# A change to a kernel

A Trainium2 kernel in raw Bass. Each change is traced through the code before it is run; then its result is given, and at the end why.

## The inputs

From the reference program:

~~~python
D_MODEL = 1024
BATCH = 1
SEQ = 512
DEPTH = 2
DEC_BATCH = 1
DEC_SEQ = 32
PAST_LEN = 256
CHUNK = 64
D_MIX = D_MODEL
D_POOL = D_MIX // 4
POOL_WINDOWS = (2, 4, 8, 16)
POOL_GROUP = D_POOL // len(POOL_WINDOWS)
POOL_HIST = max(POOL_WINDOWS) - 1
D_CONF = (D_MIX - D_POOL) // 2
CONF_WIDTH = 31
D_SC = D_MIX - D_POOL - D_CONF
SC_WIDTH = 3
D_IN = D_POOL + 2 * D_CONF + 3 * D_SC
PEER_HEADS = 8
PEER_NKEYS = 128
PEER_EXPERTS = PEER_NKEYS * PEER_NKEYS
PEER_TOPK = 16
PEER_DKEY = 128
PEER_DHALF = PEER_DKEY // 2
PEER_BLOCK = 128
EPS = 1e-6
kernel_name = 'hybrid_pool_conformer_shortconv_peer_step'
_drawn_inputs = setup_inputs
def setup_inputs(seed: int = 0) -> dict:
    key = jax.random.key(seed)
    ks = jax.random.split(key, 24)
    def nrm(k, shape, scale):
        return jax.random.normal(k, shape, jnp.float32) * scale
    return {
        'x_prompt': nrm(ks[0], (BATCH, SEQ, D_MODEL), 1.0),
        'x_sample': nrm(ks[1], (DEC_BATCH, DEC_SEQ, D_MODEL), 1.0),
        'state_pool': nrm(ks[2], (DEPTH, DEC_BATCH, POOL_HIST, D_POOL), 1.0),
        'state_dwconv': nrm(ks[3], (DEPTH, DEC_BATCH, CONF_WIDTH - 1, D_CONF), 0.5),
        'state_shortconv': nrm(ks[4], (DEPTH, DEC_BATCH, SC_WIDTH - 1, D_SC), 1.0),
        'g_mix': 1.0 + nrm(ks[5], (DEPTH, D_MODEL), 0.02),
        'w_in': nrm(ks[6], (DEPTH, D_MODEL, D_IN), D_MODEL ** -0.5),
        'w_pool': nrm(ks[7], (DEPTH, len(POOL_WINDOWS), POOL_GROUP, POOL_GROUP), POOL_GROUP ** -0.5),
        'pool_scale': 1.0 + nrm(ks[8], (DEPTH, D_POOL), 0.02),
        'w_dw': nrm(ks[9], (DEPTH, CONF_WIDTH, D_CONF), CONF_WIDTH ** -0.5),
        'b_dw': nrm(ks[10], (DEPTH, D_CONF), 0.02),
        'ln_g': 1.0 + nrm(ks[11], (DEPTH, D_CONF), 0.02),
        'ln_b': nrm(ks[12], (DEPTH, D_CONF), 0.02),
        'w_sc': nrm(ks[13], (DEPTH, SC_WIDTH, D_SC), SC_WIDTH ** -0.5),
        'w_out': nrm(ks[14], (DEPTH, D_MIX, D_MODEL), D_MIX ** -0.5),
        'g_ffn': 1.0 + nrm(ks[15], (DEPTH, D_MODEL), 0.02),
        'w_q': nrm(ks[16], (DEPTH, D_MODEL, PEER_HEADS * PEER_DKEY), D_MODEL ** -0.5),
        'sub_keys': nrm(ks[17], (DEPTH, PEER_HEADS, 2, PEER_NKEYS, PEER_DHALF), PEER_DHALF ** -0.5),
        'expert_u': nrm(ks[18], (DEPTH, PEER_EXPERTS, D_MODEL), D_MODEL ** -0.5),
        'expert_v': nrm(ks[19], (DEPTH, PEER_EXPERTS, D_MODEL), PEER_HEADS ** -0.5),
        'g_final': 1.0 + nrm(ks[20], (D_MODEL,), 0.02),
    }
def setup_inputs(seed=0):
    import zlib
    import numpy as np
    out = dict(_drawn_inputs(seed))
    spreads = {}
    factors = {'ln_b': 2.804, 'g_final': 2.953}
    for name, (base, spread) in spreads.items():
        noise = np.random.default_rng([zlib.crc32(name.encode()), seed]).standard_normal(out[name].shape)
        drawn = base * np.exp(spread * noise) if base else spread * noise
        out[name] = __import__('jax').numpy.asarray(drawn.astype(out[name].dtype))
    for name, factor in factors.items():
        out[name] = (out[name] * factor).astype(out[name].dtype)
    return out
~~~

## The kernel

This version passes the check below. Parts that the changes do not touch are left out, as marked.

~~~python
import math
from contextlib import ExitStack
import concourse.bass as bass
from concourse import mybir
ALU = mybir.AluOpType
ACT = mybir.ActivationFunctionType
AX = mybir.AxisListType
F32 = mybir.dt.float32
U32 = mybir.dt.uint32
I32 = mybir.dt.int32
P = 128
RING = 13
GROUP = 8
TICKS = 42
EPS = 1e-6
LOWEST = -3.0e38
NORM, NORM_ROWS, TURN_X, HT_SET, PROJ_A, PROJ_B, GATE_SIGMOID, HISTORY, GLU = 0, 1, 2, 3, 4, 6, 6, 6, 7
CONV, PROJ_C, POOLING, SH_COPY, POOL_MIX, POOL_KEEP, SHORT, MEAN, CENTRE = 8, 8, 9, 9, 10, 11, 12, 12, 13
OUT_A, OUT_B, SQUARE, VAR, SCALE, SILU, REPEAT, OUT_C, STATES, X1 = 13, 14, 14, 15, 16, 17, 18, 18, 19, 19
STD2, NORM2, TURN_X1, HT2_SET, QUERY, SCORES, ROUTE, FINISH, LOAD_X = 20, 21, 22, 23, 24, 26, 27, 39, 24
# ... lines 21 to 40 left out
def build(nc, A, O):
    DEPTH, D = A["g_mix"].shape
    SEQ, LS = A["x_prompt"].shape[1], A["x_sample"].shape[1]
    DP, DC, DSC = A["state_pool"].shape[3], A["state_dwconv"].shape[3], A["state_shortconv"].shape[3]
    HP, HC, HS = A["state_pool"].shape[2], A["state_dwconv"].shape[2], A["state_shortconv"].shape[2]
    NE = A["expert_u"].shape[1]
    HEADS, NK, DH = A["sub_keys"].shape[1], A["sub_keys"].shape[3], A["sub_keys"].shape[4]
    TOPK = 16
    KPICK = HEADS * TOPK
    DC8 = D // P
    CP, CC, CS = DP // P, DC // P, DSC // P
    D_IN = DP + 2 * DC + 3 * DSC
    WINDOWS = (2, 4, 8, 16)
    TILES = SEQ // P + 1
    ITEMS = len(ORDER)
    COPIES = P // LS
    SPICK = KPICK // COPIES
# ... lines 58 to 69 left out
        return COPIES if is_sample(m) else 1
    def outputs_state(m):
        return ORDER[m][1] >= TILES - 2
    def state_count(m):
# ... lines 74 to 79 stand in the diff
        if not t0 <= tick < t1:
            return range(0)
        whole = sum(weight[t0:t1])
        return range(*(lo + math.floor((hi - lo) * sum(weight[t0:t]) / whole + 1e-9) for t in (tick, tick + 1)))
# ... lines 84 to 90 left out
        both = [((i + 0.5) / len(part), p, key) for p, part in enumerate((some, others)) for i, key in enumerate(part)]
        return [key for _, _, key in sorted(both)]
    FETCHES = [key for n in range(ITEMS + 1) for tick in range(TICKS) for key in merged(u_at(n, tick), v_at(n, tick))]
    AT = {key: i for i, key in enumerate(FETCHES)}
    assert len(AT) == sum(picks(v) + width(v) for v in range(ITEMS))
    def landed(engine, key):
        engine.wait_ge(s_row[AT[key] % RING], 16 * (AT[key] // RING + 1))
# ... lines 98 to 105 left out
    GROUPS = [(v, g) for v in range(ITEMS) for g in range(width(v) // GROUP)]
    def groups_at(n, tick):
        after = v_at(n, tick + 1) if tick + 1 < TICKS else v_at(n + 1, 0)
# ... lines 109 to 125 left out
    with ExitStack() as ctx:
# ... lines 127 to 130 left out
        def sem(name):
            return ctx.enter_context(nc.semaphore(name))
        w_in = sb("w_in_sb", [P, DC8, D_IN])
        w_out = sb("w_out_sb", [P, DC8, D])
        w_q = sb("w_q_sb", [P, DC8, D])
        keys = sb("keys", [P, HEADS, NK])
        rows = sb("rows", [P, RING, D])
        xb = sb("x_mix", [P, D])
        x_out = sb("x_out", [P, D])
        hT = sb("hT", [P, DC8, P])
# ... lines 141 to 143 left out
        zbuf = sb("zbuf", [P, CC, HC + P])
        ubuf = sb("ubuf", [P, CP, HP + P])
# ... lines 146 to 155 left out
        ident = sb("ident", [P, P])
# ... lines 157 to 160 left out
        chan = sb("chan", [P, DEPTH, CC, HC + 1 + 3 + HS + 1])
        gain = sb("gain", [P, DEPTH, 2 * DC8 + CP])
# ... lines 163 to 167 left out
        keys_1 = nc.dram_tensor("keys_1", [P, HEADS * NK], F32).ap()
        NCH = HC + 1 + 3 + HS + 1
        TAP, BIAS, LNG, LNB, STAP = 0, HC + 1, HC + 2, HC + 3, HC + 4
        upper = work[:, 0:1024]
        zc = work[:, 0:384].rearrange("p (c t) -> p c t", c=CC)
        sig = work[:, 384:768].rearrange("p (c t) -> p c t", c=CC)
        lnstd = work[:, 384:512]
        win_a = work[:, 384:384 + CP * (HP + P)].rearrange("p (c t) -> p c t", c=CP)
        win_b = work[:, 672:672 + CP * (HP + P)].rearrange("p (c t) -> p c t", c=CP)
# ... lines 177 to 182 stand in the diff
        tv = work[:, 1024:1088].rearrange("p (h q k) -> p h q k", h=2, q=2)
        ti = work[:, 1088:1152].bitcast(U32).rearrange("p (h q k) -> p h q k", h=2, q=2)
        tif = work[:, 1152:1216].rearrange("p (h q k) -> p h q k", h=2, q=2)
# ... lines 186 to 190 left out
        psA, psB, psH, acc = ps("psA"), ps("psB"), ps("psH"), ps("acc")
        def tri(ap):
            return ap.rearrange("p (c t) -> p c t", t=P)
        p_u, p_val, p_gate = tri(psB[:, 0:256]), tri(psB[:, 256:640]), tri(psB[:, 640:1024])
        p_sh, p_sb = tri(psA[:, 0:384]), tri(psA[:, 384:768])
# ... lines 196 to 201 stand in the diff
        STATE_CHUNKS = [(ubuf, c, HP) for c in range(CP)] + [(zbuf, c, HC) for c in range(CC)] + \
# ... lines 203 to 209 stand in the diff
        s_wpz = sem("w_pool_cleared")
        s_wp = sem("w_pool_loaded")
        s_kld = sem("keys_loaded")
        s_ktT = sem("keys_turned")
        s_kset = sem("keys_set")
        s_k1 = sem("second_keys_copied")
        s_k1st = sem("second_keys_stored")
        s_k1ld = sem("second_keys_loaded")
        s_win = [sem(f"w_in_loaded_{j}") for j in range(4)]
        s_wout = sem("w_out_loaded")
        s_wq = sem("w_q_loaded")
        s_pA = sem("first_projection_made")
# ... lines 222 to 224 left out
        s_qry = sem("queries_made")
        s_sc2 = sem("last_scores_made")
# ... lines 227 to 234 left out
        s_hT = sem("hT_set")
        s_sig = sem("gate_sigmoid")
        s_z = sem("glu_set")
# ... lines 238 to 247 left out
        s_yp = sem("yT_pool_set")
        s_yb = sem("yT_conf_set")
        s_yc = sem("yT_short_set")
# ... lines 251 to 260 left out
        s_hT2 = sem("ffn_hT_set")
        s_h = sem("h_turned_back")
        s_qT = sem("queries_copied")
        s_sc = sem("first_scores_made")
# ... lines 265 to 282 left out
        dve_step = sem("dve_step")
# ... lines 284 to 288 left out
        def x_source(m):
# ... lines 290 to 293 left out
            return A["x_prompt"][0, m * P:(m + 1) * P, :]
        def x_loads(m):
            return 16 * sum(loads(i) for i in range(m + 1))
        def final_column(v):
            return 4 + 2 * (5, 6, 7, 8, 9).index(v)
        @block.sync
# ... lines 300 to 314 stand in the diff
                                 A["w_in"][l, 2 * j * P:(2 * j + 2) * P, :].rearrange("(c p) n -> p c n", p=P))\
                        .then_inc(s_win[j], 16)
            def load_w_out(l):
                sp.dma_start(w_out[:, :, :], A["w_out"][l].rearrange("(c p) n -> p c n", p=P)).then_inc(s_wout, 16)
            def load_w_q(l):
                sp.dma_start(w_q[:, :, :], A["w_q"][l].rearrange("(c p) n -> p c n", p=P)).then_inc(s_wq, 16)
            def load_keys():
                for l in range(DEPTH):
                    sp.dma_start(rows[:, 2 + l, :].rearrange("p (h q d) -> p h q d", h=HEADS, q=2),
                                 A["sub_keys"][l].rearrange("h q n d -> n h q d")).then_inc(s_kld, 16)
            def load_w_pool(l):
                sp.wait_ge(s_wpz, 1)
                for g in range(len(WINDOWS)):
                    r = 64 * (g % 2)
                    sp.dma_start(w_pool[r:r + 64, g // 2, r:r + 64], A["w_pool"][l, g]).then_inc(s_wp, 16)
# ... lines 330 to 338 left out
            def load_states(m):
                l = layer(m)
                sp.wait_ge(s_idsT, m)
                sp.dma_start(upper[0:HP, 0:DP], A["state_pool"][l, 0]).then_inc(s_hst, 16)
                sp.dma_start(upper[0:HC, DP:DP + DC], A["state_dwconv"][l, 0]).then_inc(s_hst, 16)
                sp.dma_start(upper[0:HS, DP + DC:D], A["state_shortconv"][l, 0]).then_inc(s_hst, 16)
            def store_states(m):
                l, o = layer(m), "sample" if is_sample(m) else "prompt"
                sp.wait_ge(s_nsc, state_count(m))
                sp.dma_start(O["new_pool_" + o][l, 0], upper[0:HP, 0:DP]).then_inc(s_nso, 16)
                sp.dma_start(O["new_dwconv_" + o][l, 0], upper[0:HC, DP:DP + DC]).then_inc(s_nso, 16)
                sp.dma_start(O["new_shortconv_" + o][l, 0], upper[0:HS, DP + DC:D]).then_inc(s_nso, 16)
# ... lines 351 to 359 stand in the diff
                    sp.wait_ge(s_x1, m + 1)
# ... lines 361 to 366 stand in the diff
                        sp.wait_ge(s_xost, 16 * i)
                    else:
                        sp.wait_ge(s_k1st, 16)
                    sp.wait_ge(s_xst, 16 * (v + 1))
                    sp.dma_start(x_out[0:width(v), :], x_mid[rows_of(v), :]).then_inc(s_xo, 16)
                for i, v in sums_at(n, tick):
                    if X_PLAN[i][0] == "sum":
                        sp.wait_ge(s_yend, v + 1)
                        sp.dma_start(x_mid[rows_of(v), :], x_out[0:width(v), :]).then_inc(s_xost, 16)
                for i, v in norms_at(n, tick):
                    sp.wait_ge(s_fin, NORMS.index(v) + 1)
                    k = ORDER[v][1]
                    dst = O["y_sample"][0] if is_sample(v) else O["y_prompt"][0, k * P:(k + 1) * P, :]
                    sp.dma_start(dst, x_out[0:width(v), :]).then_inc(s_xost, 16)
                if n == SWITCH:
                    before = sum(layer(m) == 0 for m in range(ITEMS))
                    if tick == SWITCH_W_IN:
                        sp.wait_ge(s_pC, before)
                        load_w_in(1)
                        sp.wait_ge(s_ya, before)
                        load_w_pool(1)
                    if tick == SWITCH_W_OUT:
# ... lines 389 to 395 stand in the diff
                        sp.dma_start(keys[:, :, :].rearrange("p h n -> p (h n)"), keys_1).then_inc(s_k1ld, 16)
                if (n, tick) == (ITEMS - 1, 1):
                    sp.wait_ge(s_xst, 16 * ITEMS)
                    sp.wait_ge(s_xn2, ITEMS)
                    sp.dma_start(xb[:, :], A["g_final"].rearrange("(a d) -> a d", a=1).partition_broadcast(P))\
# ... lines 401 to 407 stand in the diff
            load_w_q(0)
            for tick in range(TICKS):
                mixer(0, tick)
            for n in range(ITEMS + 2):
                for tick in range(TICKS):
# ... lines 413 to 419 left out
        def _(pool):
            nc.gpsimd.memset(w_pool[:, :, :], 0.0).then_inc(s_wpz, 1)
            nc.gpsimd.memset(ident[:, :], 0.0).then_inc(s_const, 1)
# ... lines 423 to 426 left out
            for at, (kind, m, i) in enumerate(FETCHES):
                j = at % RING
                if kind == "u":
                    if is_sample(m) and i == 0:
                        pool.wait_ge(s_ids, 4 * m + 4)
                    elif i % SPICK == 0:
                        pool.wait_ge(s_ids, 4 * m + i // SPICK + 1)
                    table, index = eu, ids[:, i:i + 1]
                else:
                    if i == 0:
# ... lines 437 to 442 stand in the diff
                                             in_offset=bass.IndirectOffsetOnAxis(ap=index, axis=0))\
                    .then_inc(s_row[j], 16)
        @block.scalar
        def _(act):
            steps = [0]
            def step(ins):
                ins.then_inc(act_step, 1)
                steps[0] += 1
            def settle():
                act.wait_ge(act_step, steps[0])
            def rms_std(src, junk, out, n, done):
                step(nc.scalar.activation(junk, src, ACT.Square, accum_out=stat[0:n, out:out + 1]))
                settle()
                nc.scalar.activation(stat[0:n, out + 1:out + 2], stat[0:n, out:out + 1], ACT.Sqrt,
                                     bias=eps[0:n, :], scale=1.0 / D).then_inc(done, 1)
            def norm_rows(m, col, inverted, done):
# ... lines 459 to 461 left out
                nc.scalar.activation(xn, xb[:, :], ACT.Copy, scale=stat[:, col + 1:col + 2]).then_inc(done, 1)
            def keep_keys():
                act.wait_ge(s_ktT, 1)
                nc.scalar.copy(keys[:, :, :].rearrange("p h n -> p (h n)"), acc[:, :]).then_inc(s_kset, 1)
                nc.scalar.copy(x_out[:, :], psH[:, :]).then_inc(s_k1, 1)
            def mixer(m, tick):
                l = layer(m)
# ... lines 469 to 477 stand in the diff
                    norm_rows(m, 0, s_inv1, s_xn)
                if tick == GATE_SIGMOID:
                    act.wait_ge(s_pA, m + 1)
                    nc.scalar.activation(sig[:, :, 0:L], p_gate[:, :, 0:L], ACT.Sigmoid).then_inc(s_sig, 1)
                if tick == SH_COPY:
                    act.wait_ge(s_pC, m + 1)
                    nc.scalar.copy(shc[:, :, 0:L], p_sh[:, :, 0:L]).then_inc(s_sh, 1)
                if tick == POOL_KEEP:
                    act.wait_ge(s_ya, m + 1)
                    for c in range(CP):
                        step(nc.scalar.activation(yT[:, c, 0:L], p_ya[:, c, 0:L], ACT.Copy,
                                                  scale=gain[:, l, 2 * DC8 + c:2 * DC8 + c + 1]))
# ... lines 490 to 497 stand in the diff
                    act.wait_ge(s_var, m + 1)
                    nc.scalar.activation(lnstd[:, 0:L], p_var[:, 0:L], ACT.Sqrt, bias=eps[:, :],
                                         scale=1.0 / DC).then_inc(s_lstd, 1)
                if tick == SILU:
                    act.wait_ge(s_xhat, m + 1)
                    for c in range(CC):
                        step(nc.scalar.activation(yT[:, CP + c, 0:L], zc[:, c, 0:L], ACT.Silu,
                                                  bias=chan[:, l, c, LNB:LNB + 1], scale=chan[:, l, c, LNG:LNG + 1]))
                    settle()
                    act.sem_inc(s_yb, 1)
                if tick == STD2:
                    act.wait_ge(s_x1, m + 1)
                    rms_std(xb[:, :], psA[:, :], 2, P, s_std2)
# ... lines 511 to 517 stand in the diff
                        nc.scalar.copy(qT[:, 4 * q:4 * q + 4, :], tri(psB[:, 512 * q:512 * q + 512]))\
                            .then_inc(s_qT, 1)
                if tick == FINISH:
                    act.wait_ge(s_e, m + 1)
# ... lines 522 to 526 left out
            def keep_coefficients(n):
                act.wait_ge(s_cturn, n + 1)
                nc.scalar.copy(coefT[:, n % 2, 0:width(n)], psH[:, 0:width(n)]).then_inc(s_cT, 1)
            def lay_out(v, g):
                k = GROUPS.index((v, g))
                act.wait_ge(s_cT, v + 1)
                if k >= 2:
                    u, before = GROUPS[k - 2]
                    done(act, ("v", u, GROUP * (before + 1) - 1))
                dst, src = laid[:, k % 2 * GROUP:(k % 2 + 1) * GROUP], coefT[:, v % 2, :]
                if is_sample(v):
                    src = src[:, g * GROUP:(g + 1) * GROUP]
                else:
                    dst = dst.rearrange("p (b a) -> p b a", a=4)
                    src = src.rearrange("p (a b) -> p b a", a=4)[:, g * GROUP // 4:(g + 1) * GROUP // 4, :]
                nc.scalar.copy(dst, src).then_inc(s_strip, 1)
            def final_std(i, v):
                n = width(v)
                if X_PLAN[i][0] == "both":
                    act.wait_ge(s_yend, v + 1)
# ... lines 547 to 555 stand in the diff
                        gelu_of(v)
                    for v in ended(n, tick, TURN):
                        keep_coefficients(v)
                    for i, v in norms_at(n, tick):
                        final_std(i, v)
                    if n + 1 < ITEMS:
                        mixer(n + 1, tick)
                    for v, g in groups_at(n, tick):
                        lay_out(v, g)
        @block.tensor
        def _(pe):
            def turn(out, in_, n=P):
# ... lines 568 to 585 stand in the diff
                last.then_inc(s_ktT, 1)
            def project_out(m, c, start, stop):
                pe.wait_ge(s_wout, 16 * (layer(m) + 1))
                for half in (0, 512):
                    last = nc.tensor.matmul(psA[:, half:half + 512], yT[:, c, :], w_out[:, c, half:half + 512],
                                            start=start, stop=stop)
                if stop:
                    last.then_inc(s_mix, 1)
            def project(m, dst, first, k):
                pe.wait_ge(s_win[k // 2], 16 * (layer(m) + 1))
                for c in range(DC8):
                    o = first + c * P
                    last = nc.tensor.matmul(dst[:, c * P:c * P + width(m)], w_in[:, k, o:o + P], hT[:, k, 0:width(m)],
                                            start=k == 0 and c % 4 == 0, stop=k == DC8 - 1, skip_group_check=True)
                return last
            def mixer(m, tick):
                l = layer(m)
                L = width(m)
                if tick == NORM:
                    if is_sample(m):
                        pe.wait_ge(s_hst, 48 * samples(m))
                        for i, (_, _, n) in enumerate(STATE_CHUNKS):
                            last = turn(psB[:, i * 32:i * 32 + n], upper[0:n, i * P:(i + 1) * P], n)
# ... lines 609 to 618 left out
                for first, dst, o, made in ((PROJ_A, psB, 0, s_pA), (PROJ_B, psA, D, s_pB)):
                    if tick in (first, first + 1):
                        for k in range(4 * (tick - first), 4 * (tick - first) + 4):
                            last = project(m, dst, o, k)
                            if k < DC8 - 1:
                                yield
                        if tick == first + 1:
                            last.then_inc(made, 1)
                if tick == PROJ_C:
                    pe.wait_ge(s_z, m + 1)
                    for k in range(DC8):
                        last = nc.tensor.matmul(p_sc2[:, 0, 0:L], w_in[:, k, 2 * D:D_IN], hT[:, k, 0:L],
                                                start=k == 0, stop=k == DC8 - 1)
                    last.then_inc(s_pC, 1)
                if tick == POOL_MIX:
                    pe.wait_ge(s_wp, 16 * (l + 1) * len(WINDOWS))
                    pe.wait_ge(s_pd, m + 1)
                    for c in range(CP):
                        last = nc.tensor.matmul(p_ya[:, c, 0:L], w_pool[:, c, :], pdif[:, c, 0:L],
# ... lines 638 to 645 stand in the diff
                        last = nc.tensor.matmul(p_mean[:, 0:L], ones[:, :], zc[:, c, 0:L],
                                                start=c == 0, stop=c == CC - 1)
                    last.then_inc(s_mean, 1)
                if tick == OUT_A:
                    pe.wait_ge(s_yc, m + 1)
                    project_out(m, 0, True, False)
# ... lines 652 to 657 left out
                if tick == VAR:
                    pe.wait_ge(s_sq, m + 1)
                    for c in range(CC):
                        last = nc.tensor.matmul(p_var[:, 0:L], ones[:, :], sig[:, c, 0:L],
                                                start=c == 0, stop=c == CC - 1)
                    last.then_inc(s_var, 1)
# ... lines 664 to 680 left out
                if tick == TURN_X1:
# ... lines 682 to 684 left out
                    for c in range(DC8):
                        last = turn(psB[:, c * P:(c + 1) * P], xn[:, c * P:(c + 1) * P])
                    last.then_inc(s_t2, 1)
                if tick in (QUERY, QUERY + 1):
                    if tick == QUERY:
                        pe.wait_ge(s_hT2, m + 1)
                        pe.wait_ge(s_wq, 16 * (l + 1))
                    for k in range(4 * (tick - QUERY), 4 * (tick - QUERY) + 4):
                        for h in range(HEADS):
                            last = nc.tensor.matmul(psB[:, h * P:(h + 1) * P], w_q[:, k, h * P:(h + 1) * P], hT[:, k, :],
                                                    start=k == 0 and h % 4 == 0, stop=k == DC8 - 1,
                                                    skip_group_check=True)
                        if k < DC8 - 1:
                            yield
                    if tick == QUERY + 1:
                        last.then_inc(s_qry, 1)
                if tick == SCORES:
                    if l == 0:
                        pe.wait_ge(s_kset, 1)
                    else:
# ... lines 705 to 711 stand in the diff
                                o = 512 * half + NK * (h % 4)
                                last = nc.tensor.matmul(dst[:, o:o + NK], qT[r, h, :], keys[r, h, :],
                                                        start=True, stop=True)
                        last.then_inc(made, 1)
                if tick == FINISH:
                    pe.wait_ge(s_idf, m + 1)
                    turn(psA[:, 0:L], idf[0:L, :], L).then_inc(s_iT, 1)
            def turn_h(n):
                if n:
                    pe.wait_ge(s_cT, n)
                pe.wait_ge(s_hT2, n + 1)
                for c in range(DC8):
                    last = turn(psH[:, c * P:(c + 1) * P], hT[:, c, :])
                last.then_inc(s_h, 1)
            def turn_coefficients(n):
                pe.wait_ge(s_coef, n + 1)
                if is_sample(n):
                    for q in range(COPIES):
                        r = slice(q * LS, (q + 1) * LS)
                        last = nc.tensor.matmul(psH[r, 0:LS], coef[r, 0:SPICK], ident[r, r], start=True, stop=True)
                else:
                    last = turn(psH[:, 0:P], coef[:, :])
                last.then_inc(s_cturn, 1)
            def add_tokens(some):
                for half in (0, 512):
                    for _, v, i in some:
                        at = AT["v", v, i]
# ... lines 739 to 746 left out
                        first = (k % 2 * GROUP + i % GROUP + 1) * LS - 1 - b
                        last = nc.tensor.matmul(acc[LS * a:LS * (a + 1), half:half + 512], strip[:, first:first + LS],
                                                rows[:, at % RING, half:half + 512], start=b == 0, stop=b == LS - 1,
# ... lines 750 to 762 stand in the diff
                        turn_coefficients(v)
                    if tick == TURN_H and n + 1 < ITEMS:
                        turn_h(n + 1)
                    tokens = v_at(n, tick)
                    some = 2 if u_at(n, tick) else 4
# ... lines 768 to 775 left out
        def _(dve):
            steps = [0]
            def step(ins):
                ins.then_inc(dve_step, 1)
                steps[0] += 1
            def settle(back=0):
                if steps[0] > back:
                    dve.wait_ge(dve_step, steps[0] - back)
# ... lines 784 to 786 left out
            def consts():
# ... lines 788 to 791 left out
                dve.sem_inc(s_ones, 1)
                dve.wait_ge(s_const, 3)
                chain(nc.vector.tensor_copy(iota_f[:, :], iota_i[:, :]))
                for g, w in enumerate(WINDOWS):
                    r = slice(64 * (g % 2), 64 * (g % 2) + 64)
                    step(nc.vector.tensor_scalar(rcnt[r, g // 2, :], iota_f[r, 0:TOPK], 1.0, float(w),
# ... lines 798 to 812 stand in the diff
                return nc.vector.tensor_tensor(
                    hT[:, :, :], ps_src[:, :].rearrange("p (c t) -> p c t", t=P),
# ... lines 815 to 827 stand in the diff
                        else:
                            step(nc.vector.scalar_tensor_tensor(out=zc[:, c, 0:L], in0=z, scalar=w,
                                                                in1=zc[:, c, 0:L], op0=ALU.mult, op1=ALU.add))
            def histories(m):
                for buf, h in ((zbuf, HC), (ubuf, HP), (mbuf, HS)):
                    if first_tile(m):
                        chain(nc.vector.memset(buf[:, :, 0:h], 0.0))
                    elif not is_sample(m):
                        chain(nc.vector.tensor_copy(buf[:, :, 0:h], buf[:, :, P:P + h]))
                yield
            def pool_windows(m):
                L = width(m)
# ... lines 840 to 891 left out
            def top16(some):
                back = len(some) - 1
                n = 512 // len(some)
                rest = [left[:, i * n:i * n + values.shape[-1]] for i, (values, _, _) in enumerate(some)]
                for values, out_v, _ in some:
                    step(nc.vector.max(out_v[:, 0:8], values))
                for values, out_v, out_i in some:
                    settle(back)
                    step(nc.vector.max_index(out_i[:, 0:8], out_v[:, 0:8], values))
                yield
                for (values, out_v, _), r in zip(some, rest):
                    step(nc.vector.match_replace(r, out_v[:, 0:8], values, LOWEST))
                yield
                for (_, out_v, _), r in zip(some, rest):
                    settle(back)
                    step(nc.vector.max(out_v[:, 8:16], r))
                for (_, out_v, out_i), r in zip(some, rest):
                    settle(back)
                    step(nc.vector.max_index(out_i[:, 8:16], out_v[:, 8:16], r))
                settle()
# ... lines 912 to 923 stand in the diff
                    step(nc.vector.tensor_tensor(
                        cand[:, h, :, :], tv[:, h, 0, :].unsqueeze(2).to_broadcast([P, TOPK, TOPK]),
                        tv[:, h, 1, :].unsqueeze(1).to_broadcast([P, TOPK, TOPK]), ALU.add))
                settle()
                yield from top16([(cand[:, h, :, :].rearrange("p a b -> p (a b)"),
# ... lines 929 to 988 left out
            def mixer(m, tick):
                l, L = layer(m), width(m)
# ... lines 991 to 993 left out
                if tick == HT_SET:
                    if is_sample(m):
# ... lines 996 to 998 left out
                        step(nc.vector.tensor_copy(zbuf[:, :, 0:HC], ph[:, CP:CP + CC, 0:HC]))
                        step(nc.vector.tensor_copy(mbuf[:, :, 0:HS], ph[:, CP + CC:DC8, 0:HS]))
                        settle()
                        dve.sem_inc(s_hist, 1)
                        yield
# ... lines 1004 to 1012 stand in the diff
                    dve.sem_inc(s_z, 1)
                if tick == POOLING:
                    yield from pool_windows(m)
                    yield
# ... lines 1017 to 1022 stand in the diff
                    yield from short_conv(m)
                if tick == CENTRE:
                    dve.wait_ge(s_mean, m + 1)
                    nc.vector.scalar_tensor_tensor(
                        out=zc[:, :, 0:L], in0=p_mean[:, 0:L].unsqueeze(1).to_broadcast([P, CC, L]),
                        scalar=-1.0 / DC, in1=zc[:, :, 0:L], op0=ALU.mult, op1=ALU.add).then_inc(s_d, 1)
# ... lines 1029 to 1034 left out
                if tick == REPEAT and is_sample(m):
# ... lines 1036 to 1038 left out
                    dve.sem_inc(s_yr, 1)
# ... lines 1040 to 1069 left out
            def take_row(n, r):
# ... lines 1071 to 1074 left out
                nc.vector.tensor_tensor_reduce(rows[:, j, :], rows[:, j, :], psH[:, :], 1.0, 0.0,
                                               ALU.mult, ALU.add, dots[:, r:r + 1]).then_inc(s_free[j], 1)
            def take_sums(i, v):
# ... lines 1078 to 1080 left out
                nc.vector.tensor_tensor(x_out[0:n, :], acc[0:n, :], x_out[0:n, :], ALU.add).then_inc(s_yend, 1)
            def final_norm(v):
                n, col = width(v), final_column(v)
                dve.wait_ge(s_gfin, 16)
                dve.wait_ge(s_fstd, NORMS.index(v) + 1)
                chain(invert_std(col, n))
# ... lines 1087 to 1093 stand in the diff
                for tick in range(TICKS):
                    for i, v in sums_at(n, tick):
                        take_sums(i, v)
# ... lines 1097 to 1112 left out
def kernel(**inputs):
# ... lines 1114 to 1119 left out
    for name in _INS:
        a = _np.ascontiguousarray(inputs[name])
        arrays[f"in_{name}"] = a
        ins[name] = nc.dram_tensor(f"in_{name}", a.shape, _mybir.dt.from_np(a.dtype), kind="ExternalInput").ap()
# ... lines 1124 to 1126 left out
    for _ in range(2):
# ... lines 1128 to 1134 left out
~~~

## The check

Each version is built for the chip and then run in the instruction-level simulator with its race detector on. The run must end, and the outputs must be finite and agree with the reference within bounds. A version can fail by a data race, a semaphore race, a deadlock, NaN or inf, wrong values, a read of memory that it has not written, or a refusal by the build. The simulator fills memory that was never written with NaN and refuses most reads of bytes that still belong to an earlier tile.

## Change 1, to the kernel above

~~~diff
--- before.py
+++ after.py
@@ -74,6 +74,10 @@
         return sum(outputs_state(i) for i in range(m + 1))
     def samples(m):
         return sum(is_sample(i) for i in range(m + 1))
+    def queried(m):
+        return m + HEADS // 2
+    def copied(m, q):
+        return 2 * m + 3 + q
     def above(m):
         return ORDER.index((layer(m) - 1, ORDER[m][1]))
     def share(weight, t0, t1, lo, hi, tick):
@@ -177,6 +181,8 @@
         pdif = work[:, 960:1216].rearrange("p (c t) -> p c t", c=CP)
         shc = yT[:, CP + CC:DC8, :]
         qT = work[:, 0:1024].rearrange("p (h t) -> p h t", t=P)
+        prod = rows[:, 5:9, :].rearrange("p r d -> p (r d)")[:, 0:(HC + 1) * P].rearrange("p (k t) -> p k t", t=P)
+        qT0 = rows[:, RING - 1, :].rearrange("p (h t) -> p h t", t=P)
         cand = work[:, 0:512].rearrange("p (h a b) -> p h a b", h=2, a=TOPK)
         left = work[:, 512:1024]
         onehot = [work[:, o:o + 512].rearrange("p (h s m) -> p h s m", h=2, s=TOPK) for o in (0, 512)]
@@ -196,6 +202,11 @@
         p_sc01, p_sc2 = tri(psA[:, 768:1024]), tri(psB[:, 0:128])
         p_mean, p_var = psB[:, 768:896], psB[:, 896:1024]
         p_ya = tri(psB[:, 512:768])
+        q0 = [tri(ps[:, o:o + 256]) for ps in (psB, psH) for o in (0, 512)]
+        def scores0(pair, h, half):
+            o = 512 * half + 256 * (pair == 3) + NK * h
+            return (psA, acc, psB, psB)[pair][:, o:o + NK]
+        p_u0, p_c2 = tri(acc[:, 0:256]), acc[:, 512:640]
         TAPS = HC // CONV_TICKS + 1
         def taps_of(tick):
             return range(TAPS * (tick - CONV), min(TAPS * (tick - CONV + 1), HC + 1))
@@ -203,7 +214,13 @@
                        [(mbuf, c, HS) for c in range(CS)]
         s_const = sem("consts_made")
         s_ones = sem("vector_consts_made")
-        s_prm = sem("params_loaded")
+        s_prm = sem("taps_loaded")
+        s_gn = sem("gains_loaded")
+        s_gnT = sem("gains_turned")
+        s_gnS = sem("gains_stored")
+        s_u0 = sem("first_u_made")
+        s_p2 = sem("first_tap_products_made")
+        s_c2 = sem("first_tap_sums_made")
         s_prmT = sem("params_turned")
         s_prmS = sem("params_stored")
         s_gfin = sem("g_final_loaded")
@@ -300,15 +317,16 @@
         def _(sp):
             def load_params():
                 for l in range(DEPTH):
+                    for name, r, n in (("g_mix", 0, DC8), ("g_ffn", DC8, DC8), ("pool_scale", 2 * DC8, CP)):
+                        sp.dma_start(rows[r:r + n, 1, l * P:(l + 1) * P],
+                                     A[name][l].rearrange("(c p) -> c p", p=P)).then_inc(s_gn, 16)
+                for l in range(DEPTH):
                     taps = rows[0:NCH, 0, l * DC:(l + 1) * DC]
                     sp.dma_start(taps[TAP:TAP + HC + 1, :], A["w_dw"][l]).then_inc(s_prm, 16)
                     sp.dma_start(taps[BIAS:BIAS + 1, :], A["b_dw"][l:l + 1, :]).then_inc(s_prm, 16)
                     sp.dma_start(taps[LNG:LNG + 1, :], A["ln_g"][l:l + 1, :]).then_inc(s_prm, 16)
                     sp.dma_start(taps[LNB:LNB + 1, :], A["ln_b"][l:l + 1, :]).then_inc(s_prm, 16)
                     sp.dma_start(taps[STAP:NCH, :], A["w_sc"][l]).then_inc(s_prm, 16)
-                    for name, r, n in (("g_mix", 0, DC8), ("g_ffn", DC8, DC8), ("pool_scale", 2 * DC8, CP)):
-                        sp.dma_start(rows[r:r + n, 1, l * P:(l + 1) * P],
-                                     A[name][l].rearrange("(c p) -> c p", p=P)).then_inc(s_prm, 16)
             def load_w_in(l):
                 for j in range(4):
                     sp.dma_start(w_in[:, 2 * j:2 * j + 2, :],
@@ -351,9 +369,6 @@
             def mixer(m, tick):
                 if tick == 0 and is_sample(m):
                     load_states(m)
-                if m == 0 and tick == SQUARE:
-                    sp.wait_ge(s_k1, 1)
-                    sp.dma_start(keys_1, x_out[:, :]).then_inc(s_k1st, 16)
                 if tick == STD2 and outputs_state(m):
                     store_states(m)
                 if tick == X1:
@@ -361,6 +376,9 @@
                     sp.dma_start(x_mid[rows_of(m), :], xb[0:width(m), :]).then_inc(s_xst, 16)
                 if tick == LOAD_X and m + 1 < ITEMS:
                     load_x(m + 1)
+                if tick == LOAD_X and m == 0:
+                    sp.wait_ge(s_k1, 1)
+                    sp.dma_start(keys_1, x_out[:, :]).then_inc(s_k1st, 16)
             def edges(n, tick):
                 for i, v in loads_at(n, tick):
                     if i:
@@ -389,7 +407,7 @@
                         sp.wait_ge(s_mix, before)
                         load_w_out(1)
                     if tick == SWITCH_W_Q:
-                        sp.wait_ge(s_qry, before)
+                        sp.wait_ge(s_qry, queried(before - 1))
                         load_w_q(1)
                         sp.wait_ge(s_sc2, before)
                         sp.wait_ge(s_k1st, 16)
@@ -401,7 +419,6 @@
                         .then_inc(s_gfin, 16)
             load_x(0)
             load_params()
-            load_w_in(0)
             load_keys()
             load_w_pool(0)
             load_w_out(0)
@@ -437,6 +454,8 @@
                         pool.wait_ge(s_idsT, m + 1)
                     a, b = place(m, i)
                     table, index = ev, idsT[:, m % 2, LS * a + b:LS * a + b + 1]
+                if at == RING - 1:
+                    pool.wait_ge(s_sc2, 1)
                 if at >= RING:
                     pool.wait_ge(s_free[j], at // RING)
                 nc.gpsimd.indirect_dma_start(out=rows[:, j, :], out_offset=None, in_=table[:, :],
@@ -469,9 +488,7 @@
                 L = width(m)
                 if tick == NORM:
                     act.wait_ge(s_x, x_loads(m))
-                    if m == 0:
-                        act.wait_ge(s_prmS, 2)
-                    else:
+                    if m:
                         act.wait_ge(s_idsT, m)
                     rms_std(xb[:, :], psA[:, :], 0, P, s_std1)
                 if tick == NORM_ROWS:
@@ -490,8 +507,6 @@
                     settle()
                     act.sem_inc(s_yp, 1)
                 if tick == SQUARE:
-                    if m == 0:
-                        keep_keys()
                     act.wait_ge(s_d, m + 1)
                     nc.scalar.activation(sig[:, :, 0:L], zc[:, :, 0:L], ACT.Square).then_inc(s_sq, 1)
                 if tick == VAR:
@@ -511,7 +526,7 @@
                 if tick == NORM2:
                     norm_rows(m, 2, s_inv2, s_xn2)
                 if tick == SCORES:
-                    act.wait_ge(s_qry, m + 1)
+                    act.wait_ge(s_qry, queried(m))
                     if outputs_state(m):
                         act.wait_ge(s_nso, 48 * state_count(m))
                     for q in range(2):
@@ -547,9 +562,31 @@
                 else:
                     act.wait_ge(s_xo, 16 * (i + 1))
                 rms_std(x_out[0:n, :], work[0:n, 0:D], final_column(v), n, s_fstd)
+            def first_products():
+                act.wait_ge(s_z, 1)
+                for k in range(HC + 1):
+                    step(nc.scalar.activation(prod[:, k, :], zbuf[:, CC - 1, k:k + P], ACT.Copy,
+                                              scale=chan[:, 0, CC - 1, k:k + 1]))
+                settle()
+                act.sem_inc(s_p2, 1)
+            def first_queries():
+                for pair in range(HEADS // 2):
+                    act.wait_ge(s_qry, pair + 1)
+                    nc.scalar.copy(qT0[:, 2 * pair:2 * pair + 2, :], q0[pair])\
+                        .then_inc(s_qT, 1)
+            for j in range(4):
+                act.dma_start(w_in[:, 2 * j:2 * j + 2, :],
+                              A["w_in"][0, 2 * j * P:(2 * j + 2) * P, :].rearrange("(c p) n -> p c n", p=P))\
+                    .then_inc(s_win[j], 16)
             act.wait_ge(s_ones, 1)
-            for tick in range(TICKS):
+            for tick in range(SCORES):
                 mixer(0, tick)
+                if tick == GATE_SIGMOID:
+                    first_products()
+                if tick == NORM2:
+                    keep_keys()
+            first_queries()
+            mixer(0, FINISH)
             for n in range(ITEMS + 2):
                 for tick in range(TICKS):
                     for v in ended(n, tick, GELU):
@@ -568,18 +605,21 @@
                 return nc.tensor.transpose(out, in_, ident[0:n, 0:n])
             def params():
                 pe.wait_ge(s_const, 3)
-                pe.wait_ge(s_prm, 16 * 8 * DEPTH)
+                pe.wait_ge(s_gn, 16 * 3 * DEPTH)
+                for l in range(DEPTH):
+                    n = 2 * DC8 + CP
+                    last = turn(psH[:, l * 64:l * 64 + n], rows[0:n, 1, l * P:(l + 1) * P], n)
+                last.then_inc(s_gnT, 1)
+                pe.wait_ge(s_prm, 16 * 5 * DEPTH)
                 for l in range(DEPTH):
                     for c in range(CC):
                         o = (l * CC + c) * 64
-                        turn(acc[:, o:o + NCH], rows[0:NCH, 0, l * DC + c * P:l * DC + (c + 1) * P], NCH)
-                for l in range(DEPTH):
-                    n = 2 * DC8 + CP
-                    last = turn(psH[:, l * 64:l * 64 + n], rows[0:n, 1, l * P:(l + 1) * P], n)
+                        last = turn(acc[:, o:o + NCH], rows[0:NCH, 0, l * DC + c * P:l * DC + (c + 1) * P], NCH)
                 last.then_inc(s_prmT, 1)
             def turn_keys():
                 pe.wait_ge(s_kld, 16 * DEPTH)
-                pe.wait_ge(s_prmS, 2)
+                pe.wait_ge(s_gnS, 1)
+                pe.wait_ge(s_prmS, 1)
                 for l, dst in enumerate((acc, psH)):
                     for h in range(HEADS):
                         last = turn(dst[:, h * P:(h + 1) * P], rows[:, 2 + l, h * P:(h + 1) * P])
@@ -638,8 +678,6 @@
                                                 start=True, stop=True)
                     last.then_inc(s_ya, 1)
                 if tick == MEAN:
-                    if m == 0:
-                        turn_keys()
                     pe.wait_ge(s_yp, m + 1)
                     pe.wait_ge(s_zc, m + 1)
                     for c in range(CC):
@@ -705,7 +743,7 @@
                         pe.wait_ge(s_k1ld, 16)
                     for q, dst, made in ((0, psA, s_sc), (1, psB, s_sc2)):
                         yield
-                        pe.wait_ge(s_qT, 2 * m + 1 + q)
+                        pe.wait_ge(s_qT, copied(m, q))
                         for h in range(4 * q, 4 * q + 4):
                             for half in range(2):
                                 r = slice(half * DH, (half + 1) * DH)
@@ -750,13 +788,82 @@
                                                 skip_group_check=True)
                         if half:
                             last.then_inc(s_free[at % RING], 1)
+            def first_projection():
+                pe.wait_ge(s_hT, 1)
+                for k in range(DC8):
+                    pe.wait_ge(s_win[k // 2], 16)
+                    for c in range(CP, DC8):
+                        last = nc.tensor.matmul(psB[:, c * P:(c + 1) * P], w_in[:, k, c * P:(c + 1) * P], hT[:, k, :],
+                                                start=k == 0 and c in (CP, 4), stop=k == DC8 - 1,
+                                                skip_group_check=True)
+                last.then_inc(s_pA, 1)
+                pe.wait_ge(s_prmS, 1)
+                for k in range(DC8):
+                    for c in range(CP):
+                        last = nc.tensor.matmul(p_u0[:, c, :], w_in[:, k, c * P:(c + 1) * P], hT[:, k, :],
+                                                start=k == 0 and c == 0, stop=k == DC8 - 1, skip_group_check=True)
+                last.then_inc(s_u0, 1)
+            def first_conv():
+                pe.wait_ge(s_p2, 1)
+                for k in range(HC + 1):
+                    last = nc.tensor.matmul(p_c2, ident[:, :], prod[:, k, :], start=k == 0, stop=k == HC)
+                last.then_inc(s_c2, 1)
+            def first_queries():
+                pe.wait_ge(s_hT2, 1)
+                pe.wait_ge(s_wq, 16)
+                def queries(pair):
+                    for k in range(DC8):
+                        for h in (2 * pair, 2 * pair + 1):
+                            last = nc.tensor.matmul(q0[pair][:, h % 2, :], w_q[:, k, h * P:(h + 1) * P], hT[:, k, :],
+                                                    start=k == 0 and h % 2 == 0, stop=k == DC8 - 1,
+                                                    skip_group_check=True)
+                    last.then_inc(s_qry, 1)
+                def scores(pair):
+                    for h in (2 * pair, 2 * pair + 1):
+                        for half in range(2):
+                            r = slice(half * DH, (half + 1) * DH)
+                            last = nc.tensor.matmul(scores0(pair, h % 2, half), qT0[r, h, :], keys[r, h, :], start=True, stop=True)
+                    return last
+                queries(0)
+                pe.wait_ge(s_kset, 1)
+                pe.wait_ge(s_qT, 1)
+                scores(0).then_inc(s_sc, 1)
+                queries(1)
+                pe.wait_ge(s_qT, 2)
+                scores(1).then_inc(s_sc, 1)
+                pe.wait_ge(s_k1, 1)
+                queries(2)
+                queries(3)
+                pe.wait_ge(s_qT, 4)
+                turn_h(0)
+                scores(2)
+                scores(3).then_inc(s_sc2, 1)
             params()
             pe.wait_ge(s_ones, 1)
-            for tick in range(TICKS):
-                if tick == ROUTE:
-                    turn_h(0)
+            for _ in mixer(0, TURN_X):
+                pass
+            first_projection()
+            for tick in (PROJ_B, PROJ_B + 1, PROJ_C):
                 for _ in mixer(0, tick):
                     pass
+            for _ in mixer(0, POOL_MIX):
+                pass
+            first_conv()
+            pe.wait_ge(s_yc, 1)
+            pe.wait_ge(s_yp, 1)
+            project_out(0, 0, True, False)
+            for _ in mixer(0, MEAN):
+                pass
+            project_out(0, 1, False, False)
+            for tick in (VAR, OUT_B, OUT_C):
+                for _ in mixer(0, tick):
+                    pass
+            turn_keys()
+            for _ in mixer(0, TURN_X1):
+                pass
+            first_queries()
+            for _ in mixer(0, FINISH):
+                pass
             for n in range(ITEMS + 1):
                 for tick in range(TICKS):
                     for v in ended(n, tick, TURN):
@@ -798,15 +905,19 @@
                                                  ALU.add, ALU.min))
                 settle()
                 chain(nc.vector.reciprocal(rcnt[:, :, :], rcnt[:, :, :]))
+            def gains():
+                dve.wait_ge(s_gnT, 1)
+                nc.vector.tensor_copy(
+                    gain[:, :, :],
+                    psH[:, 0:DEPTH * 64].rearrange("p (g r) -> p g r", r=64)[:, :, 0:2 * DC8 + CP])\
+                    .then_inc(s_gnS, 1)
+                dve.wait_ge(s_gnS, 1)
+            def channels():
                 dve.wait_ge(s_prmT, 1)
                 nc.vector.tensor_copy(
                     chan[:, :, :, :].rearrange("p l c r -> p (l c) r"),
                     acc[:, 0:DEPTH * CC * 64].rearrange("p (g r) -> p g r", r=64)[:, :, 0:NCH]).then_inc(s_prmS, 1)
-                nc.vector.tensor_copy(
-                    gain[:, :, :],
-                    psH[:, 0:DEPTH * 64].rearrange("p (g r) -> p g r", r=64)[:, :, 0:2 * DC8 + CP])\
-                    .then_inc(s_prmS, 1)
-                dve.wait_ge(s_prmS, 2)
+                dve.wait_ge(s_prmS, 1)
             def invert_std(col, n=P):
                 return nc.vector.reciprocal(stat[0:n, col + 1:col + 2], stat[0:n, col + 1:col + 2])
             def scale_turned(ps_src, l, first):
@@ -815,13 +926,14 @@
                     gain[:, l, first:first + DC8].unsqueeze(2).to_broadcast([P, DC8, P]), ALU.mult)
             def taps(m, some):
                 l, L = layer(m), width(m)
+                chunks = CC if m else CC - 1
                 for k in some:
                     if k % 3 == 2:
                         yield
-                    for c in range(CC):
+                    for c in range(chunks):
                         z = zbuf[:, c, k:k + L]
                         w = chan[:, l, c, k:k + 1]
-                        settle(CC - 1 if k else 0)
+                        settle(chunks - 1 if k else 0)
                         if k == 0:
                             step(nc.vector.tensor_scalar(zc[:, c, 0:L], z, w, chan[:, l, c, BIAS:BIAS + 1],
                                                          ALU.mult, ALU.add))
@@ -912,12 +1024,16 @@
             def top_keys(m, pair):
                 q = pair // 2
                 src = psB if q else psA
-                if pair == 0:
-                    dve.wait_ge(s_sc, m + 1)
+                some = [(h, half) for h in range(2) for half in range(2)]
+                if m == 0 and pair < 2:
+                    dve.wait_ge(s_sc, pair + 1)
+                elif m == 0:
+                    dve.wait_ge(s_sc2, 1)
+                elif pair == 0:
+                    dve.wait_ge(s_sc, m + 2)
                     dve.wait_ge(s_sc2, m + 1)
-                yield from top16([(src[:, o:o + NK], tv[:, h, half, :], ti[:, h, half, :])
-                                  for h in range(2) for half in range(2)
-                                  for o in (512 * half + NK * (2 * (pair % 2) + h),)])
+                yield from top16([(src[:, o:o + NK] if m else scores0(pair, h, half), tv[:, h, half, :], ti[:, h, half, :])
+                                  for h, half in some for o in (512 * half + NK * (2 * (pair % 2) + h),)])
                 chain(nc.vector.tensor_copy(tif[:, :, :, :], ti[:, :, :, :]))
             def top_sums(m, pair):
                 for h in range(2):
@@ -1004,9 +1120,14 @@
                     dve.wait_ge(s_t1, m + 1)
                     scale_turned(psA, l, 0).then_inc(s_hT, 1)
                 if tick == HISTORY:
-                    yield from histories(m)
-                    dve.wait_ge(s_pA, m + 1)
-                    step(nc.vector.tensor_copy(ubuf[:, :, HP:HP + L], p_u[:, :, 0:L]))
+                    if m:
+                        yield from histories(m)
+                        dve.wait_ge(s_pA, m + 1)
+                    else:
+                        dve.wait_ge(s_u0, 1)
+                    step(nc.vector.tensor_copy(ubuf[:, :, HP:HP + L], (p_u if m else p_u0)[:, :, 0:L]))
+                    if m == 0:
+                        settle()
                 if tick == GLU:
                     dve.wait_ge(s_sig, m + 1)
                     chain(nc.vector.tensor_tensor(zbuf[:, :, HC:HC + L], p_val[:, :, 0:L], sig[:, :, 0:L], ALU.mult))
@@ -1017,6 +1138,10 @@
                 if CONV <= tick < CONV + CONV_TICKS:
                     yield from taps(m, taps_of(tick))
                     if tick == CONV + CONV_TICKS - 1:
+                        if m == 0:
+                            dve.wait_ge(s_c2, 1)
+                            step(nc.vector.tensor_scalar(zc[:, CC - 1, :], p_c2, chan[:, l, CC - 1, BIAS:BIAS + 1], None,
+                                                         ALU.add))
                         settle()
                         dve.sem_inc(s_zc, 1)
                 if tick == SHORT:
@@ -1087,7 +1212,17 @@
                 nc.vector.scalar_tensor_tensor(out=x_out[0:n, :], in0=x_out[0:n, :], scalar=stat[0:n, col + 1:col + 2],
                                                in1=xb[0:n, :], op0=ALU.mult, op1=ALU.mult).then_inc(s_fin, 1)
             consts()
-            for tick in range(TICKS):
+            gains()
+            for tick in (NORM_ROWS, HT_SET):
+                for _ in mixer(0, tick):
+                    pass
+            channels()
+            for _ in histories(0):
+                pass
+            for tick in (GLU, CONV, HISTORY, CONV + 1, CONV + 2, SHORT, CONV + 3):
+                for _ in mixer(0, tick):
+                    pass
+            for tick in range(CENTRE, TICKS):
                 for _ in mixer(0, tick):
                     pass
             for n in range(ITEMS + 2):
~~~

### Trace

1. The hunks, in order.
- Helpers `queried(m)` = m+4 and `copied(m, q)` = 2m+3+q.
- Views: `prod` on `rows` slots 5 to 8, `qT0` on slot 12.
- PSUM views: `q0`, `scores0`, `p_u0` = acc 0:256, `p_c2` = acc 512:640.
- Semaphores `s_gn`, `s_gnT`, `s_gnS`, `s_u0`, `s_p2`, `s_c2`.
- Sync: gains load first on `s_gn`; the `keys_1` store moves from SQUARE to LOAD_X; the switch waits on `queried(before - 1)`; `load_w_in(0)` leaves.
- Pool: `at == 12` waits for `s_sc2` 1.
- Scalar: the `s_prmS` wait goes; `keep_keys` moves after NORM2; `first_products`, `first_queries` and the `w_in` loads are new.
- Tensor: params split in two; `turn_keys` moves; `first_projection`, `first_conv`, `first_queries` and a new order for item 0.
- Vector: `gains`, `channels`, two-chunk taps, new waits in `top_keys`, `p_u0`, `p_c2`, a new order.

2. Do the parameter counts agree? `s_gn` gets 3 loads for each of 2 layers, 96, and the wait is 96. `s_prm` gets 10 loads, 160, and the wait is 160. Gains go to psH columns 0:18 and 64:82. Channels take six blocks of 64 in acc 0:384, with NCH = 30+1+3+2+1 = 37. `gains` waits for `s_gnT` and `channels` for `s_prmT`, and each waits for its own copy's increment. `s_prmS` now gets one increment and the printed waits ask for 1.

3. Can scalar NORM run without `s_prmS`? It reads `xb` behind `s_x` and `eps` behind `s_ones`, and dumps into psA, while the tensor engine writes psH and acc. The chain to psA's next writer runs std1, inv1, xn. `gain` is first read on vector after its own wait, and `chan` on scalar only behind `s_z`, which follows `channels`.

4. `w_in` comes from the scalar queue. The projection waits for `s_win[k // 2]` at 16. The layer 1 load waits for `s_pC`, so the two increments of each `s_win[j]` are ordered and 32 stays right.

5. `first_projection`. Columns c = 2..7 go to psB 256:1024; c = 2 starts bank 0 and c = 4 starts bank 1, each on the first matmul in its bank. That matches `p_val` 256:640 and `p_gate` 640:1024. `p_u0` then overwrites acc bank 0 after `s_prmS` 1, when channels have been read. Vector reaches `channels` before GLU and needs nothing later from tensor, so no cycle.

6. Vector order: histories, GLU, CONV, HISTORY, ticks 9, 10, 12, 11. GLU waits for `s_sig`, which follows `s_pA`. HISTORY waits for `s_u0`, issued before PROJ_B, then settles, and tick 9 pools from `ubuf`. Could pooling overwrite `sig` (work 384:768) too early? GLU is the reader and is chained; zc is 0:384, clear of the windows.

7. Taps with two chunks. At k = 1, c = 0, two tap steps are issued and `settle(1)` waits for one, which is (0,0), the value needed. At c = 1 three are issued and two awaited, covering (0,1). Steps inserted between CONV ticks only push the older tap further back. At k = 30 the same holds.

8. `first_products` waits for `s_z`, so zbuf history and body are set. k = 30 reads 30:158 = HC+P. prod needs 31*128 = 3968 of 4096 columns. Keys sit in slots 2 and 3, parameters in 0 and 1. `settle()` precedes `s_p2`. `first_conv` sums all 31 through the identity into acc bank 1, start at k = 0. Vector waits for `s_c2`, adds the bias into `zc[:, 2]`, settles, then raises `s_zc`. The bias enters once, since chunk 2 is skipped in taps.

9. A cycle around SHORT? Tensor: PROJ_B, PROJ_C (needs `s_z`), POOL_MIX (needs `s_pd`, tick 9), `first_conv` (needs `s_p2`), then `s_yc`. Scalar: sigmoid, products, SH_COPY (needs `s_pC`), POOL_KEEP (needs `s_ya`). Vector: SHORT needs the copied shc, then tick 11 needs `s_c2`. Each waited item is issued earlier on its engine; no loop.

10. Banks in that stretch. PROJ_C writes psB bank 0 after GLU has read `p_val`. POOL_MIX writes bank 1 after sigmoid and GLU. The vector read of `p_u0` is in acc bank 0 and `p_c2` in bank 1, different banks. The early `project_out(0, 0)` overwrites psA after `s_yc`, so short_conv and SH_COPY are finished, and `s_yp` covers `yT[:, 0:2]`. MEAN writes psB bank 1 after `s_yp`. The rest of OUT_A is left out; the new order issues chunks 0 and 1, and the rest of OUT_B is not shown.

11. `turn_keys` overwrites acc and psH. Tensor has passed `s_zc`, which vector raised after reading `p_u0` and `p_c2`; `s_gnS` covers psH. `keep_keys` follows NORM2 on scalar, and TURN_X1 needs only NORM2's output, so no wait crosses.

12. `first_queries`, with psB bank 0, psB bank 1, psH bank 0, psH bank 1 for the four pairs. `queries(0)` follows `s_hT2`, after psB was read. `scores(0)` writes psA, last touched by scalar STD2, which precedes `s_hT2`. `scores(1)` writes acc after `s_kset`. `queries(2)` follows `s_k1`. `turn_h(0)` and `scores(2)`, which reuse psH and psB, follow `s_qT` 4, so all copies are out. Do the two halves, rows 0:64 and 64:128, share a bank? The Trainium skill's PSUM page says that writes from different row tiles of one tiling mode into one bank and quadrant at the same time collide. `512 * half` puts them in separate banks for every pair; pair 3 takes columns 256:512.

13. Readers. Pair 0 waits for `s_sc` 1 (psA), pair 1 for 2 (acc), pairs 2 and 3 for `s_sc2` (psB). While vector reads psA, tensor writes acc, psB and psH. cand and left lie in work, but item 0's queries now lie in `rows`, so starting early overwrites no query. The acc accumulation for item 0 needs coefficients computed later on vector.

14. `qT0` is slot 12. Fetch 12 waits for `s_sc2` 1, after the last score reads it; fetch 25 is held by `s_free`. Slots 2, 3 and 5 to 8 are fetched after `s_ids`, downstream of `s_sc` 1, which is after `turn_keys` and `first_conv` on tensor.

15. Counts for later items. `s_qry`: 4 for item 0, then 5 for item 1 = `queried(1)`. `s_qT`: 4, then 5 and 6 = `copied(1, 0)`, `copied(1, 1)`. `s_sc`: 2, then 3 = m+2. `s_sc2` is still m+1. The last item follows the same lines.

16. `keys_1` store: sync waits for `s_k1` at LOAD_X; the first load into `x_out` waits for `s_k1st`, as does the layer 1 key reload. Scalar reaches `keep_keys` without needing that store, so sync does not block.

17. Weighing: no fault stands. The riskiest new access is `qT0` in gather slot 12, closed by `pool.wait_ge(s_sc2, 1)`; next is acc's reuse for `p_u0`, closed by `pe.wait_ge(s_prmS, 1)`. What remains is the left-out tails of OUT_A and OUT_B. The forecast is a pass.

Verdict before the run: it passes the check (chance of passing: 86 in 100).

### Result

The version passed the check. It also gave the right result on a Trainium2 chip.

## Why change 1 passed

A near version failed with a data race:

~~~text
PsumBankConflict: PSUM bank conflict (core 0): PE WRITE(psA) and the earlier DVE READ(psA) both use PSUM bank 0, partitions 0-31, and nothing orders them: the earlier instruction is DVE instruction #124 and engine PE is only synchronized with DVE instructions through #113.
Prior Instruction I-16781 : DVE MatchReplace out=[dt.float32@work_set+768:[[1440, 128], [1, 128]]] in=[dt.float32@work_set+1056:[[1440, 128], [1, 8]], dt.float32@psA_set+128:[[1024, 128], [1, 128]]] imm_value=-3e+38  update:S[dve_step]++1
[cut]
~~~

From that version to this one (the hunks that bear on the fault; 2 others are left out):

~~~diff
--- before.py
+++ after.py
@@ -203,4 +203,8 @@
         p_mean, p_var = psB[:, 768:896], psB[:, 896:1024]
         p_ya = tri(psB[:, 512:768])
+        q0 = [tri(ps[:, o:o + 256]) for ps in (psB, psH) for o in (0, 512)]
+        def scores0(pair, h, half):
+            o = 512 * half + 256 * (pair == 3) + NK * h
+            return (psA, acc, psB, psB)[pair][:, o:o + NK]
         p_u0, p_c2 = tri(acc[:, 0:256]), acc[:, 512:640]
         TAPS = HC // CONV_TICKS + 1
@@ -811,28 +815,28 @@
                     for k in range(DC8):
                         for h in (2 * pair, 2 * pair + 1):
-                            last = nc.tensor.matmul(psB[:, h * P:(h + 1) * P], w_q[:, k, h * P:(h + 1) * P], hT[:, k, :],
-                                                    start=k == 0 and h % 4 == 0, stop=k == DC8 - 1,
+                            last = nc.tensor.matmul(q0[pair][:, h % 2, :], w_q[:, k, h * P:(h + 1) * P], hT[:, k, :],
+                                                    start=k == 0 and h % 2 == 0, stop=k == DC8 - 1,
                                                     skip_group_check=True)
                     last.then_inc(s_qry, 1)
-                def scores(pair, dst):
+                def scores(pair):
                     for h in (2 * pair, 2 * pair + 1):
                         for half in range(2):
                             r = slice(half * DH, (half + 1) * DH)
-                            o = 512 * half + NK * (h % 4)
-                            last = nc.tensor.matmul(dst[:, o:o + NK], qT0[r, h, :], keys[r, h, :], start=True, stop=True)
+                            last = nc.tensor.matmul(scores0(pair, h % 2, half), qT0[r, h, :], keys[r, h, :], start=True, stop=True)
                     return last
                 queries(0)
                 pe.wait_ge(s_kset, 1)
                 pe.wait_ge(s_qT, 1)
-                scores(0, psA).then_inc(s_sc, 1)
+                scores(0).then_inc(s_sc, 1)
                 queries(1)
                 pe.wait_ge(s_qT, 2)
-                scores(1, psA).then_inc(s_sc, 1)
+                scores(1).then_inc(s_sc, 1)
+                pe.wait_ge(s_k1, 1)
                 queries(2)
                 queries(3)
+                pe.wait_ge(s_qT, 4)
                 turn_h(0)
-                pe.wait_ge(s_qT, 4)
-                scores(2, psB)
-                scores(3, psB).then_inc(s_sc2, 1)
+                scores(2)
+                scores(3).then_inc(s_sc2, 1)
             params()
             pe.wait_ge(s_ones, 1)
@@ -1028,7 +1033,6 @@
                     dve.wait_ge(s_sc, m + 2)
                     dve.wait_ge(s_sc2, m + 1)
-                yield from top16([(src[:, o:o + NK], tv[:, h, half, :], ti[:, h, half, :])
-                                  for h in range(2) for half in range(2)
-                                  for o in (512 * half + NK * (2 * (pair % 2) + h),)])
+                yield from top16([(src[:, o:o + NK] if m else scores0(pair, h, half), tv[:, h, half, :], ti[:, h, half, :])
+                                  for h, half in some for o in (512 * half + NK * (2 * (pair % 2) + h),)])
                 chain(nc.vector.tensor_copy(tif[:, :, :, :], ti[:, :, :, :]))
             def top_sums(m, pair):
~~~

The easiest place to break was the overlap in `first_queries`. `scores(0)` raises `s_sc`, and the vector engine starts pair 0's `top16` on psA while the tensor engine goes on to `scores(1)`, with no wait for those reads.

`return (psA, acc, psB, psB)[pair][:, o:o + NK]` keeps this safe: pair 1 goes to acc and pairs 2 and 3 to psB. `top_keys` reads through the same `scores0`.

In the near version, `scores(1, psA)` wrote psA 256:512 and 768:1024. The message shows a MatchReplace reading 128 columns from psA+128, which are head 1, half 0 of pair 0, against a PE write in bank 0. The columns are disjoint but the bank is shared. The message does not print the PE instruction; `scores(1, psA)` is likely.

The deciding rule is in both the message and the PSUM page: two engines on one bank and quadrant need an order, whichever columns they touch.

`q0` also gives each pair's queries its own bank. Back-to-back `queries(2)` and `queries(3)` therefore do not meet the scalar copy of pair 2, as they could in psB bank 1 of the near version; no message shows that pair. Using psH is covered by `pe.wait_ge(s_k1, 1)`, and the reuse of psB by `pe.wait_ge(s_qT, 4)`.

The trace in hindsight. The forecast was right. Steps 12 and 13 decided it: step 12 places each pair's queries and scores by bank, and step 13 sets the vector reads of psA against tensor writes to acc, psB and psH, the very overlap that failed in the near version. Step 17 ranked the `qT0` slot and `p_u0` higher. 

Step 10's doubt about the tails of OUT_A and OUT_B rested on left-out lines; the passing run and the right chip result show no fault from them there. Step 13's claim that acc's accumulation for item 0 comes late enough also leans partly on lines not printed.

To carry over. When a phase is split so that one engine reads early results while the tensor engine makes later ones, list the PSUM bank of every concurrent read and write. Disjoint columns of one bank do not protect the pair.
